# A change to a kernel

A Trainium2 kernel in raw Bass. Each change is traced through the code before it is run; then its result is given, and at the end why.

## The inputs

From the reference program:

~~~python
D_MODEL = 1024
BATCH = 1
SEQ = 256
DEPTH = 2
ATTN_HEADS = 8
ATTN_HEAD_DIM = 64
ATTN_WIDTH = ATTN_HEADS * ATTN_HEAD_DIM
IDX_HEADS = 4
IDX_HEAD_DIM = 64
MAX_TOPK = 256
Q_BLOCK = 128
HGRN_HEADS = 4
HGRN_KEY_DIM = 128
HGRN_VAL_DIM = 128
HGRN_F_WIDTH = HGRN_HEADS * HGRN_KEY_DIM
HGRN_WIDTH = HGRN_HEADS * HGRN_VAL_DIM
HGRN_CHUNK = 64
D_FF = -(-8 * D_MODEL // (3 * 256)) * 256
ROPE_THETA = 10000.0
EPS = 1e-6
IN_WIDTHS = (ATTN_WIDTH, ATTN_WIDTH, ATTN_WIDTH,
             IDX_HEADS * IDX_HEAD_DIM, IDX_HEAD_DIM, IDX_HEADS,
             HGRN_F_WIDTH, HGRN_F_WIDTH, HGRN_WIDTH, HGRN_WIDTH,
             D_MODEL, D_MODEL)
D_IN = sum(IN_WIDTHS)
DEPTH_2 = 1
D_MIX = D_MODEL
ATTN_WIDTH_2 = D_MIX // 2
HEAD_DIM = 64
N_HEADS = ATTN_WIDTH_2 // HEAD_DIM
CONV_WIDTH = D_MIX - ATTN_WIDTH_2
CONV_GROUPS = CONV_WIDTH // HEAD_DIM
CONV_K = 31
D_IN_2 = 3 * ATTN_WIDTH_2 + N_HEADS + 2 * CONV_WIDTH
D_FF_2 = int(math.ceil((8 * D_MODEL / 3) / 256) * 256)
def setup_inputs(seed=0):
    out = dict(first_inputs(seed))
    for name, value in second_inputs(seed + 1).items():
        if name != "x":
            out[name + "_2"] = value
    return out
def setup_inputs(seed=0):
    import zlib
    import numpy as np
    out = dict(_drawn_inputs(seed))
    spreads = {}
    factors = {'norm_mix': 4.07,
     'norm_ffn': 4.4,
     'q_norm': 8.0,
     'k_norm': 8.0,
     'hgrn_norm': 8.0,
     'hgrn_lower_bound': 6.234,
     'conv_b_2': 64.0,
     'conv_ln_g_2': 37.312,
     'conv_ln_b_2': 200.0,
     'mix_pre_g_2': 13.019,
     'mix_post_g_2': 34.224,
     'ffn_pre_g_2': 27.312,
     'ffn_post_g_2': 36.6,
     'ada_b_2': 4.0}
    for name, (base, spread) in spreads.items():
        noise = np.random.default_rng([zlib.crc32(name.encode()), seed]).standard_normal(out[name].shape)
        drawn = base * np.exp(spread * noise) if base else spread * noise
        out[name] = __import__('jax').numpy.asarray(drawn.astype(out[name].dtype))
    for name, factor in factors.items():
        out[name] = (out[name] * factor).astype(out[name].dtype)
    return out
~~~

## The kernel

This version passes the check below. Parts that the changes do not touch are left out, as marked.

~~~python
import math
from contextlib import ExitStack
import numpy as np
import concourse.bass as bass
from concourse import mybir
F32 = mybir.dt.float32
F32R = mybir.dt.float32r
I32 = mybir.dt.int32
U8 = mybir.dt.uint8
ALU = mybir.AluOpType
ACT = mybir.ActivationFunctionType
AX = mybir.AxisListType.X
P = 128
# ... lines 14 to 16 left out
KC = D // P
DH = 64
# ... lines 19 to 21 left out
RH = 4
CH = 64
FF = 2816
FS = FF // 256
CONV_K = 31
SCALE = DH ** -0.5
EPS = 1e-6
# ... lines 29 to 34 stand in the diff
COLS = {}
for _name, _n in (("norm_mix", 16), ("norm_ffn", 16), ("hgrn_norm", 2), ("lb", 8), ("mix_pre", 8), ("mix_post", 8),
                  ("ffn_pre", 8), ("ffn_post", 8), ("ada_b", 48), ("conv_b", 4), ("ln_g", 4), ("ln_b", 4),
                  ("c", 8), ("conv_w", 4 * CONV_K), ("b_f", 1)):
    COLS[_name] = (sum(n for _, n in COLS.values()), _n)
NPAR = sum(n for _, n in COLS.values())
CCOLS = {"ident": (0, 128), "vis": (128, 256), "inv": (384, 32), "eps": (416, 1)}
NCON = 417
W_AQ, W_AK, W_AV, W_IQ, W_IK, W_HQ, W_HF, W_HI, W_HG, W_GA, W_GB = (
# ... lines 44 to 46 left out
PADW = T + CONV_K - 1
def ffn_units(b):
    out = []
    for i in range(FS):
        out += [("gate", b, i, UC * i, UC), ("up", b, i, FF + UC * i, UC)]
        if i:
            out.append(("down", b, i - 1, 0, 0))
    out.append(("down", b, FS - 1, 0, 0))
    return out
def plan_units():
    units = []
    for b in range(2):
# ... lines 59 to 66 stand in the diff
    for name, w, kind in (("gate0", V_GATE, "fm"), ("val0", V_VAL, "fm"),
                          ("gate1", V_GATE + UC, "fm"), ("val1", V_VAL + UC, "fm"), ("f", V_F, "fm"),
                          ("q0", V_Q, "fm"), ("q1", V_Q + UC, "fm"), ("k0", V_K, "fm"), ("k1", V_K + UC, "fm"),
                          ("v0", V_V, "tm"), ("v1", V_V + UC, "tm")):
        units.append((kind, 2, name, w, UC if name != "f" else P))
    units += [("out", 2, j, UC * j, UC) for j in range(4)]
    units += ffn_units(2)
    return units
UNITS = plan_units()
# ... lines 76 to 85 stand in the diff
            n_ada += 1
        loads.append(("unit", m))
    return loads, {x: n for n, x in enumerate(loads)}
def dmas_of(load):
    return 2 if load[0] == "unit" and UNITS[load[1]][0] == "merge" else 1
LOADS, LOAD_OF = plan_raw()
LANDED = []
for _n, _x in enumerate(LOADS):
# ... lines 94 to 102 left out
    count, bank, last, out = {"act": 0, "dve": 0, "gu": 0}, 0, {}, []
# ... lines 104 to 118 left out
def build(nc, a, out):
    base = (nc.sbuf_base + 31) // 32 * 32
    def at(name, shape, dt, off_kb):
        return nc.alloc_sbuf_tensor_at(name, shape, dt, offset=base + int(off_kb * 1024))[:]
    raw = [at(f"raw{i}", [P, 2048], F32, 8 * i) for i in range(RAW)]
    wh = [at(f"w_hi{i}", [P, 2048], F32R, 48 + 8 * i) for i in range(SPL)]
    wl = [at(f"w_lo{i}", [P, 2048], F32R, 72 + 8 * i) for i in range(SPL)]
# ... lines 126 to 131 left out
    scr = at("scratch", [P, RH, T], F32, 124)
    rs = at("rstd", [P, T], F32, 128)
    q_tm = at("q_tm", [P, NT, 512], F32, 128)
    k_tm = at("k_tm", [P, NT, 512], F32, 132)
    hq = at("hgrn_q", [P, RH, T], F32, 128)
    hk = at("hgrn_k", [P, RH, T], F32, 132)
    qT = at("qT", [P, 4, T], F32, 136)
    kT = at("kT", [P, 4, T], F32, 140)
# ... lines 140 to 144 left out
    hg = at("hgrn_gate", [P, RH, T], F32, 148)
# ... lines 146 to 151 left out
    bcum = at("bcum", [P, RH, T], F32, 159)
    mdec = [at("decay0", [P, RH, T], F32, 163), at("decay1", [P, RH, T], F32, 120),
            at("decay2", [P, RH, T], F32, 136)]
    rso = at("rstd_o", [P, RH, T], F32, 163)
    prT = at("probsT", [P, H, NT, P], F32, 167)
    AT0 = at("AT0", [P, RH, T], F32, 167)
    AT1 = at("AT1", [P, RH, P], F32, 171)
# ... lines 159 to 162 left out
    ga = at("gate_a", [P, KC, T], F32, 183)
    gb = at("gate_b", [P, KC, T], F32, 191)
# ... lines 165 to 167 left out
    lbt = at("lb_tmp", [P, 4, RH], F32, 189)
# ... lines 169 to 198 left out
    lbs = small("lower_bound", [P, 2, RH])
    oml = small("one_minus_lb", [P, 2, RH])
# ... lines 201 to 212 left out
    eps = con[:, CCOLS["eps"][0]:CCOLS["eps"][0] + 1]
# ... lines 214 to 216 left out
    S = [nc.alloc_psum_tensor(f"stream{i}", [P, 512], F32)[:] for i in range(4)]
    A = [nc.alloc_psum_tensor(f"steps{i}", [P, 512], F32)[:] for i in range(4)]
# ... lines 219 to 222 left out
        def at(self, b, i=0):
            return self.sem, b * self.n + i + 1
# ... lines 225 to 229 left out
        def step(self):
            self.count += 1
            self.last = (self.sem, self.count)
            return self.sem, 1
        def mark(self, event):
            event.seen += 1
            self.last = (event.sem, event.seen)
            return event.sem, 1
# ... lines 238 to 250 left out
    ada_out = Event("ada_evacuated")
# ... lines 252 to 255 left out
    qk_sq, qk_ss, qk_rs, qk_rot, qk_t, qkT_set = (Event(n, k) for n, k in (
        ("qk_squares", 2), ("qk_sums", 2), ("qk_rstd", 2), ("qk_rotated", 2), ("qk_transposed", 4), ("qkT_set", 4)))
# ... lines 258 to 260 left out
    r_lf, r_k, r_dif, r_exp, r_m, r_lv, r_o, r_sq, r_var, r_rs, r_y, r_hi, r_lo, r_free = (
# ... lines 262 to 266 left out
    g_sig = Event("gates_set", 2)
# ... lines 268 to 278 left out
    def unit(b, name):
        return next(m for m, u in enumerate(UNITS) if u[1] == b and u[2] == name and u[0] in ("tm", "fm"))
    def ncols(m):
        return {"down": UC, "merge": UC}.get(UNITS[m][0], UNITS[m][4])
    def bank(m, i=0):
        return S[BANKS[m][0][i]]
    def evacuated(m):
        return evac[evac_engine(UNITS[m])], BANKS[m][2]
# ... lines 287 to 294 left out
    def load(sp, n):
        what, i = LOADS[n]
        slot, done = raw[n % RAW], landed[n % RAW]
        if n >= RAW:
            kind, j = LOADS[n - RAW]
            sp.wait_ge(split_lo if kind == "unit" else ada_done, j + 1)
        if what == "ada":
            sp.dma_start(slot.rearrange("p (k n) -> p k n", n=UC), block_cols(a["ada_w_2"], 0, UC * i, UC))\
# ... lines 303 to 305 left out
        if kind == "merge":
            half = slot.rearrange("p (k n) -> p k n", n=UC)
# ... lines 308 to 313 left out
        else:
            src = {"tm": "w_in", "fm": "w_in", "out": "w_out", "gate": "w_ffn_in", "up": "w_ffn_in"}[kind]
# ... lines 316 to 332 left out
    def _(pe):
        cur = [0]
        ada = [0, 0]
        def three(dst, w_h, w_l, x_h, x_l, start, stop):
            pe.matmul(dst, w_h, x_h, start=start, stop=False, skip_group_check=True)
            pe.matmul(dst, w_h, x_l, start=False, stop=False, skip_group_check=True)
            return pe.matmul(dst, w_l, x_h, start=False, stop=stop, skip_group_check=True)
        def stream(count, before=None):
            for _ in range(count):
# ... lines 342 to 346 left out
                hi = wh[m % SPL][:, 0:n_k * (2048 // n_k if kind == "down" else w)]
                lo = wl[m % SPL][:, 0:n_k * (2048 // n_k if kind == "down" else w)]
                hi = hi.rearrange("p (k n) -> p k n", k=n_k)
# ... lines 350 to 355 left out
                def ready(k):
                    for x in wait.pop(k, ()):
                        pe.wait_ge(*x)
                if kind == "tm":
                    for t in range(NT):
                        ts = slice(P * t, P * t + P)
                        for k in range(KC):
                            ready(k)
                            dst = bank(m)[:, UC * t:UC * t + w]
                            pe.matmul(dst, hh[:, k, ts], hi[:, k, :], start=k == 0, stop=False)
                            pe.matmul(dst, hl[:, k, ts], hi[:, k, :], start=False, stop=False)
                            mm = pe.matmul(dst, hh[:, k, ts], lo[:, k, :], start=False, stop=k == KC - 1)
                elif kind == "merge":
                    for half, (x_h, x_l) in enumerate(((ya_h, ya_l), (yh_h, yh_l))):
                        ready(4 * half)
                        for n in range(2):
                            for k in range(4):
                                ws = (slice(None), 4 * half + k, slice(P * n, P * n + P))
                                mm = three(bank(m, half)[:, T * n:T * n + T], hi[ws], lo[ws], x_h[:, k, :],
                                           x_l[:, k, :], k == 0, k == 3)
                elif kind == "down":
# ... lines 377 to 379 left out
                    for n in range(KC):
                        for k in range(2):
                            ws = (slice(None), k, slice(P * n, P * n + P))
                            mm = three(A[n // 2][:, T * (n % 2):T * (n % 2) + T], hi[ws], lo[ws], g_h[:, k, :],
                                       g_l[:, k, :], name == 0 and k == 0 and n % 2 == 0,
                                       name == FS - 1 and k == 1)
                else:
                    for n in range(w // P):
                        for k in range(KC):
# ... lines 389 to 393 left out
                            mm = three(bank(m)[:, T * n:T * n + T], hi[ws], lo[ws], x_h[:, kk, :], x_l[:, kk, :],
                                       k == 0, k == KC - 1)
                mm.then_inc(unit_done, 1)
        def modulation(n):
            if ada[1]:
                pe.wait_ge(*ada_out.at(0, ada[1] - 1))
            for j in range(n):
                i = ada[0]
                pe.wait_ge(ada_summed, i + 1)
                w = raw[LOAD_OF[("ada", i)] % RAW]
                for c in range(2):
                    mm = pe.matmul(A[3][:, 2 * j + c:2 * j + c + 1], w[:, P * c:P * c + P], ones[:, 0:1],
                                   start=True, stop=True)
                mm.then_inc(ada_done, 1)
                ada[0] += 1
            ada[1] += 1
# ... lines 410 to 430 left out
        def attend(b, qt, free):
            n_s = P * (qt + 1)
            qs = slice(P * qt, P * qt + P)
            for x in free:
                pe.wait_ge(*x)
            for n, h in enumerate(HEAD_ORDER):
                o = DH * (h % 2)
                dst = logit_bank(h)[:, 0:n_s]
                mm = pe.matmul(dst, qT[o:o + DH, h // 2, qs], kT[o:o + DH, h // 2, 0:n_s], start=True, stop=b < 2)
                if b == 2:
                    mm = pe.matmul(dst, ident[o:o + 8, o + h:o + h + 1].broadcast_to([8, P]), cumn[o:o + 8, 0:n_s],
                                   start=False, stop=True)
                if n % 2:
                    mm.then_inc(a_lg.sem, 1)
            yield
            pe.wait_ge(*a_ex.at(b, qt))
            n_t = 0
            for h in range(H):
                for s in range(qt + 1):
                    mm = pe.transpose(A[n_t // 4][:, P * (n_t % 4):P * (n_t % 4) + P], pr[:, h, P * s:P * s + P], ident)
                    n_t += 1
                    if n_t % 4 == 0:
                        mm.then_inc(a_pt.sem, 1)
            yield
            pv = A[2] if qt == 0 else A[0]
            for h in range(H):
                if h % (4 // (qt + 1)) == 0:
                    pe.wait_ge(*a_pte.at(b, (0, 2)[qt] + h // (4 // (qt + 1))))
                for s in range(qt + 1):
                    mm = pe.matmul(pv[:, DH * h:DH * h + DH], prT[:, h, s, :], v[:, s, DH * h:DH * h + DH],
                                   start=s == 0, stop=s == qt)
            mm.then_inc(a_pv.sem, 1)
            yield
            pe.wait_ge(*a_y.at(b, qt))
            dst = A[3] if qt == 0 else A[1]
            for c in range(4):
                mm = pe.transpose(dst[:, P * c:P * c + P], ytm[:, qt, P * c:P * c + P], ident)
            mm.then_inc(a_yt.sem, 1)
            yield
# ... lines 470 to 486 stand in the diff
                mm = pe.transpose(A[2][:, P * t:P * t + P], ikr[:, t, :], ident)
            mm.then_inc(i_t.sem, 1)
            stream(1)
            pe.wait_ge(*iT_set.upto(b))
            for qt in range(NT):
                n_s = P * (qt + 1)
# ... lines 493 to 496 left out
                    rows = slice(DH * (h % 2), DH * (h % 2) + DH)
                    mm = pe.matmul(banks[h % 2][:, T * (h // 2):T * (h // 2) + n_s],
                                   iqT[rows, h // 2, P * qt:P * qt + P], ikT[rows, 0:n_s], start=True, stop=True)
                mm.then_inc(s_mm.sem, 1)
            stream(2)
# ... lines 502 to 512 stand in the diff
            next(first)
            stream(1)
            pe.wait_ge(*evacuated(unit(b, "av1")))
# ... lines 516 to 521 stand in the diff
            next(second)
            stream(1)
# ... lines 524 to 529 stand in the diff
            for t in range(NT):
                for c in range(RH):
# ... lines 532 to 540 stand in the diff
                m = mdec[i % 3]
                for t in range(NT):
                    for c in range(RH):
                        x = m[:, c, P * t:P * t + P]
                        mm = pe.matmul(A[2 * ((i + 1) % 2) + t][:, P * c:P * c + P], x, x, start=True, stop=True)
                    mm.then_inc(r_lv.sem, 1)
            pe.wait_ge(*r_m.at(b, 7))
            pe.wait_ge(*r_free.at(b, 11))
            for c in range(RH):
# ... lines 550 to 555 stand in the diff
                dst = A[2 + c // 2][:, T * (c % 2):T * (c % 2) + T]
                pe.matmul(dst, v[:, 0, P * c:P * c + P], AT0[:, c, :], start=True, stop=False,
                          skip_group_check=True)
                mm = pe.matmul(dst[:, P:T], v[:, 1, P * c:P * c + P], AT1[:, c, :], start=False, stop=True,
# ... lines 560 to 585 stand in the diff
        next(first)
        next(first)
        second = attend(2, 1, [a_lo.at(2, 0)])
        for _ in range(4):
            next(second)
        pe.wait_ge(*a_lo.at(2, 1))
# ... lines 592 to 599 left out
        stream(1, {0: [a_lo.upto(2)], 4: [c_lo.at(0)]})
        stream(3)
# ... lines 602 to 606 left out
    def _(act):
        lane = Lane("act_lane")
# ... lines 609 to 614 left out
        def f(out_, in_, func, **kw):
            return act.activation(out_, in_, func, **kw)
        def split(m):
            if m >= len(UNITS):
                return
            ld = LOAD_OF[("unit", m)]
            act.wait_ge(landed[ld % RAW], LANDED[ld])
            if m >= SPL:
                act.wait_ge(unit_done, m - SPL + 1)
            n = 2048 if UNITS[m][0] in ("down", "merge") else KC * ncols(m)
            f(wh[m % SPL][:, 0:n], raw[ld % RAW][:, 0:n], ACT.Copy).then_inc(split_hi, 1)
        def tick(n=1):
            for _ in range(n):
                cur[0] += 1
                split(cur[0] - 1 + SPL)
        def here():
            return cur[0] - 1
        def emptied():
            lane.last = (evac["act"], BANKS[here()][2])
            return evac["act"], 1
        def unit_in(m=None):
            act.wait_ge(unit_done, (here() if m is None else m) + 1)
        def b2(m):
            return bank(m).rearrange("p (c t) -> p c t", c=2)
        def rstd(dst, src, n, ev_in, ev_out):
            act.wait_ge(*ev_in)
            f(dst, src, ACT.Ln, scale=1.0 / n, bias=eps[0:dst.shape[0], :]).then_inc(*lane.step())
            act.wait_ge(*lane.last)
            f(dst, dst, ACT.Exp, scale=-0.5).then_inc(*lane.mark(ev_out))
        def norm(ni, x_ready):
# ... lines 645 to 647 left out
            rstd(rs, A[0][:, 0:T], D, n_ms.at(ni), n_rs)
            for j in range(4):
                act.wait_ge(*n_hn.at(ni, j))
                f(hh[:, 2 * j:2 * j + 2, :], hn[:, 2 * j:2 * j + 2, :], ACT.Copy).then_inc(*lane.mark(n_hi))
        def post(i, src):
            for j in range(4):
                ins, ready, ev = src(j)
                act.wait_ge(*ready)
                ins_ = f(y2[:, 2 * j:2 * j + 2, :], ins, ACT.Copy)
                if ev is None:
                    ins_.then_inc(*lane.mark(y_copied))
                else:
                    ins_.then_inc(*ev)
                    lane.last = (ev[0], BANKS[UOUT[2] + j][2])
# ... lines 662 to 665 left out
            rstd(rs, A[0][:, 0:T], D, p_ms.at(i), p_rs)
        def attend(b, qt):
            n_s = P * (qt + 1)
            act.wait_ge(*a_mx.at(b, qt))
            for h in range(H):
                ins = f(pr[:, h, 0:n_s], pr[:, h, 0:n_s], ACT.Exp, scale=SCALE, bias=mx[:, qt, h:h + 1],
                        accum_out=den[:, qt, h:h + 1])
                if h == H - 1:
                    ins.then_inc(*lane.mark(a_ex))
                else:
                    ins.then_inc(*lane.step())
            yield
            n_b = 2 * (qt + 1)
            for i in range(n_b):
                act.wait_ge(*a_pt.at(b, (0, 2)[qt] + i))
                if qt == 0:
                    dst = prT[:, 4 * i:4 * i + 4, 0, :]
                else:
                    dst = prT[:, 2 * i:2 * i + 2, :, :].rearrange("p h s q -> p (h s) q")
                f(dst, A[i].rearrange("p (n q) -> p n q", n=4), ACT.Copy).then_inc(*lane.mark(a_pte))
            yield
            act.wait_ge(*a_yt.at(b, qt))
            src = (A[3] if qt == 0 else A[1]).rearrange("p (c q) -> p c q", c=4)
            f(ya_h[:, :, P * qt:P * qt + P], src, ACT.Copy).then_inc(*lane.mark(a_hi))
            yield
        def feed_forward(b):
            for i in range(FS):
                tick()
                unit_in()
                if i >= 2:
                    act.wait_ge(*f_gu.at(b, i - 2))
                f(sg[i % 2], bank(here()), ACT.Silu).then_inc(*emptied())
                tick()
                act.wait_ge(*f_gu.at(b, i))
                if i >= 2:
                    act.wait_ge(unit_done, UFF[b] + 3 * (i - 2) + 5)
                f(gu_h[i % 2].rearrange("p c t -> p (c t)"), gu, ACT.Copy).then_inc(f_hi.sem, 1)
# ... lines 703 to 706 left out
        def mixer(b, x_ready):
# ... lines 708 to 713 left out
            unit_in()
            f(iq, b2(here()), ACT.Copy).then_inc(*emptied())
            tick()
            unit_in()
            f(ikw[:, :, 0:IKW], b2(here())[:, :, 0:IKW], ACT.Copy).then_inc(*emptied())
            for j in range(2):
                tick()
                unit_in()
                f(q_tm[:, :, UC * j:UC * j + UC], b2(here()), ACT.Copy).then_inc(*emptied())
                if j == 0:
                    for i, (dst, src) in enumerate(((iqT.rearrange("p c t -> p (c t)"), A[1]), (ikT, A[2][:, 0:T]))):
                        act.wait_ge(*i_t.at(b, i))
                        f(dst, src, ACT.Copy).then_inc(*lane.mark(iT_set))
            act.wait_ge(*lane.last)
            f(qsq, q_tm, ACT.Square).then_inc(*lane.mark(qk_sq))
            for qt in range(NT):
# ... lines 730 to 733 left out
                for i in range(2):
                    src = (A[2 + i] if qt == 0 else A[i]).rearrange("p (c t) -> p c t", c=2)
                    ins = f(rel.rearrange("p (c i) t -> p i c t", i=2)[:, i, :, 0:n_s], src[:, :, 0:n_s], ACT.Relu,
                            scale=DH ** -0.5)
                    if i:
                        ins.then_inc(*lane.mark(s_relu))
                    else:
                        ins.then_inc(*lane.step())
                if qt == 0:
                    qk_rstd(b, 0)
            for j in range(2):
                tick()
                unit_in()
                f(k_tm[:, :, UC * j:UC * j + UC], b2(here()), ACT.Copy).then_inc(*emptied())
            act.wait_ge(*qk_ss.at(b, 0))
            act.wait_ge(*lane.last)
            f(qsq, k_tm, ACT.Square).then_inc(*lane.mark(qk_sq))
            for i in range(2):
                act.wait_ge(*qk_t.at(b, i))
                f(qT[:, 2 * i:2 * i + 2, :].rearrange("p c t -> p (c t)"), A[2 + i], ACT.Copy).then_inc(*lane.mark(qkT_set))
            qk_rstd(b, 1)
            for j in range(2):
# ... lines 756 to 767 stand in the diff
            first, second = attend(b, 0), attend(b, 1)
            next(first)
            tick()
            unit_in()
            f(hq[:, 0:2, :], b2(here()), ACT.Silu).then_inc(*emptied())
            next(first)
            tick()
            unit_in()
            f(hq[:, 2:4, :], b2(here()), ACT.Silu).then_inc(*emptied())
            tick()
# ... lines 778 to 820 stand in the diff
                f(hh[:, 2 * j:2 * j + 2, :].rearrange("p c t -> p (c t)"), mixa[j % 2], ACT.Copy).then_inc(*lane.mark(g_hi))
            tick(4)
            norm(2 * b + 1, lambda j: evacuated(UOUT[b] + j))
            feed_forward(b)
        def qk_rstd(b, i):
            rstd(qss[:, i, :], qss[:, i, :], DH, qk_ss.at(b, i), qk_rs)
        for m in range(SPL):
# ... lines 828 to 832 left out
        f(lbt[:, 0:2, :], lbt[:, 0:2, :], ACT.Exp).then_inc(*lane.mark(lb_exp))
# ... lines 834 to 836 left out
        for j in range(2):
            tick()
            unit_in()
            if j:
                act.wait_ge(*evacuated(unit(2, "val0")))
            f(sgate, b2(here()), ACT.Sigmoid).then_inc(*emptied())
            tick()
        tick()
        unit_in()
        z = bank(here())[0:8, 0:T]
        bf = pc("b_f")[0:8, :]
        f(lfa, z, ACT.Abs, bias=bf).then_inc(*lane.step())
        act.wait_ge(*lane.last)
        f(lfa, lfa, ACT.Exp, scale=-1.0).then_inc(*lane.step())
        act.wait_ge(*lane.last)
        f(lfa, lfa, ACT.Ln, bias=1.0).then_inc(*lane.mark(c_f))
        for dst in (qT, kT):
            for j in range(2):
                tick()
                unit_in()
                f(dst[:, 2 * j:2 * j + 2, :], b2(here()), ACT.Copy).then_inc(*emptied())
        for j in range(2):
            tick()
            unit_in()
            f(v[:, :, UC * j:UC * j + UC], b2(here()), ACT.Copy).then_inc(*emptied())
        for qt in range(NT):
            for _ in attend(2, qt):
                pass
        act.wait_ge(*c_ms.at(0))
        f(rs, A[0][:, 0:T], ACT.Copy, scale=1.0 / 512).then_inc(*lane.mark(c_mu))
        act.wait_ge(*c_cen.at(0))
        f(scr, cv, ACT.Square).then_inc(*lane.mark(c_sq))
        rstd(rs, A[1][:, 0:T], 512, c_var.at(0), c_rs)
        act.wait_ge(*c_aff.at(0))
        for c in range(4):
            ins = f(cv[:, c, :], cv[:, c, :], ACT.Silu, bias=pc("ln_b", c))
            ins.then_inc(*lane.mark(c_act)) if c == 3 else ins.then_inc(*lane.step())
        act.wait_ge(*lane.last)
        f(yh_h, cv, ACT.Copy).then_inc(*lane.mark(c_hi))
        post(0, lambda j: (b2(UOUT[2] + j), (unit_done, UOUT[2] + j + 1), (evac["act"], 1)))
# ... lines 877 to 880 left out
    def _(dve):
        lane = Lane("dve_lane")
# ... lines 883 to 885 left out
        def split(m):
            if m >= len(UNITS):
                return
            ld = LOAD_OF[("unit", m)]
            dve.wait_ge(split_hi, m + 1)
            if m >= SPL:
                dve.wait_ge(unit_done, m - SPL + 1)
            n = 2048 if UNITS[m][0] in ("down", "merge") else KC * ncols(m)
            tt(wl[m % SPL][:, 0:n], raw[ld % RAW][:, 0:n], wh[m % SPL][:, 0:n].bitcast(F32), ALU.subtract)\
                .then_inc(split_lo, 1)
            lane.last = (split_lo, m + 1)
        def tick(n=1):
            for _ in range(n):
                cur[0] += 1
                split(cur[0] - 1 + SPL)
        def here():
            return cur[0] - 1
        def unit_in(m=None):
            dve.wait_ge(unit_done, (here() if m is None else m) + 1)
        def emptied():
            lane.last = (evac["dve"], BANKS[here()][2])
            return evac["dve"], 1
        def norm(ni, g, shift=None):
            dve.wait_ge(*n_rs.at(ni))
            for k in range(KC):
                ins = stt(hn[:, k, :], xT[:, k, :], g(k), rs, ALU.mult, ALU.mult)
                if shift:
                    ins.then_inc(*lane.step())
                    dve.wait_ge(*lane.last)
                    ins = ts_(hn[:, k, :], hn[:, k, :], shift(k), None, ALU.add)
                ins.then_inc(*lane.mark(n_hn)) if k % 2 else ins.then_inc(*lane.step())
# ... lines 917 to 920 left out
        def modulation(n):
            dve.wait_ge(ada_done, n_ada[0] + n)
            flat = mod.rearrange("p j c -> p (j c)")[:, 2 * n_ada[0]:2 * (n_ada[0] + n)]
            tt(flat, A[3][:, 0:2 * n], pc("ada_b", 2 * n_ada[0], 2 * n), ALU.add).then_inc(*lane.mark(ada_out))
            n_ada[0] += n
# ... lines 926 to 944 left out
        def select(b, qt):
# ... lines 946 to 949 left out
            for h in range(IH):
# ... lines 951 to 953 left out
                else:
                    dve.wait_ge(*lane.last)
                    ins = stt(sc, rel[:, h, 0:n_s], w, sc, ALU.mult, ALU.add)
                    ins.then_inc(*lane.mark(s_used)) if h == IH - 1 else ins.then_inc(*lane.step())
# ... lines 958 to 971 left out
        def attend(b, qt, bias):
            n_s = P * (qt + 1)
            if qt:
                dve.wait_ge(*a_pt.at(b, 1))
            for n, h in enumerate(HEAD_ORDER):
                if n % 2 == 0:
                    dve.wait_ge(*a_lg.at(b, 4 * qt + n // 2))
                dve.tensor_tensor_reduce(pr[:, h, 0:n_s], logit_bank(h)[:, 0:n_s], bias,
                                            1.0, TAKEN, ALU.add, ALU.max, mx[:, qt, h:h + 1]).then_inc(*lane.step())
            dve.wait_ge(*lane.last)
            ts_(mx[:, qt, :], mx[:, qt, :], -SCALE, None, ALU.mult).then_inc(*lane.mark(a_mx))
            yield
            dve.wait_ge(*a_ex.at(b, qt))
            dve.reciprocal(den[:, qt, :], den[:, qt, :]).then_inc(*lane.step())
            dve.wait_ge(*lane.last)
            dve.wait_ge(*a_pv.at(b, qt))
            pv = A[2] if qt == 0 else A[0]
            tt(ytm[:, qt, :].rearrange("p (h d) -> p h d", h=H), pv.rearrange("p (h d) -> p h d", h=H),
                      den[:, qt, :].unsqueeze(2).broadcast_to([P, H, DH]), ALU.mult).then_inc(*lane.mark(a_y))
            yield
            dve.wait_ge(*a_hi.at(b, qt))
            src = (A[3] if qt == 0 else A[1]).rearrange("p (c q) -> p c q", c=4)
            qs = slice(P * qt, P * qt + P)
            tt(ya_l[:, :, qs], src, ya_h[:, :, qs].bitcast(F32), ALU.subtract).then_inc(*lane.mark(a_lo))
            yield
        def decay_arg(b, i):
            m = mdec[i % 3]
            if i < 7:
# ... lines 1000 to 1002 left out
                ref = bv[:, :, 0, h - 1:h].broadcast_to([P, RH * T // (2 * h), h])
# ... lines 1004 to 1007 left out
                tt(mv[:, :, 0, :], ref, bv[:, :, 0, :], ALU.subtract).then_inc(*lane.mark(r_dif))
            else:
                mv = m.rearrange("p c (n h) -> p c n h", h=CH)
                bv = bcum.rearrange("p c (n h) -> p c n h", h=CH)
                def last(n):
                    return bv[:, :, n, CH - 1:CH].broadcast_to([P, RH, CH])
# ... lines 1014 to 1018 left out
                tt(mv[:, :, 0, :], mv[:, :, 0, :], last(1), ALU.add).then_inc(*lane.mark(r_dif))
        def decay_mul(b, i):
            m = mdec[i % 3]
            h = LEVELS[i] if i < 7 else P
            dve.wait_ge(*r_exp.at(b, i))
# ... lines 1024 to 1026 left out
        def take(b, i):
            dve.wait_ge(*(r_free.at(b, 2 * i - 1) if i else r_diag.upto(b)))
            if i == 7:
                dve.wait_ge(*r_lv.at(b, 16))
                dve.tensor_copy(AT0[:, :, P:T], A[0].rearrange("p (c t) -> p c t", c=RH)).then_inc(*lane.mark(r_free))
                return
            for t in range(NT):
                dst = AT0[:, :, 0:P] if t == 0 else AT1
                dve.wait_ge(*r_lv.at(b, 2 + 2 * i + t))
                mask = msk[:, i, :].unsqueeze(1).broadcast_to([P, RH, P])
                dve.copy_predicated(dst, mask, A[2 * ((i + 1) % 2) + t].rearrange("p (c t) -> p c t", c=RH)).then_inc(*lane.mark(r_free))
        def feed_forward(b):
            for i in range(FS):
                tick()
                tick()
                unit_in()
                dve.wait_ge(evac["act"], BANKS[here() - 1][2])
# ... lines 1044 to 1046 left out
                tt(gu, bank(here()), sg[i % 2], ALU.mult).then_inc(*lane.mark(f_gu))
                dve.wait_ge(*f_hi.at(b, i))
                if i >= 2:
                    dve.wait_ge(unit_done, UFF[b] + 3 * (i - 2) + 5)
# ... lines 1051 to 1055 left out
        def mixer(b):
            norm(2 * b, lambda k: pc("norm_mix", 8 * b + k))
            if b == 0:
                setup_tables()
            for i in range(2):
                g = gqk[:, b, i, :].unsqueeze(1).broadcast_to([P, NT, DH])
                tt(tcos[:, i], cosT, g, ALU.mult).then_inc(*lane.step())
# ... lines 1063 to 1069 stand in the diff
            xs, rt = rotate(iq, IH, cosT, sinT)
            tt(xs, xs, rt, ALU.add).then_inc(*lane.mark(i_rot))
            tick()
            dve.wait_ge(*evacuated(unit(b, "ikw")))
            ts_(iwh, ikw[:, :, DH:IKW], IH ** -0.5, None, ALU.mult).then_inc(*lane.step())
            dve.wait_ge(*lane.last)
# ... lines 1076 to 1084 left out
            second = select(b, 1)
            next(second)
# ... lines 1087 to 1090 left out
            for _ in second:
# ... lines 1092 to 1094 left out
            first, second = attend(b, 0, sel[:, 0, 0:P]), attend(b, 1, sel[:, 1, :])
            dve.wait_ge(*lane.last)
            next(first)
            tick()
            dve.wait_ge(*evacuated(unit(b, "hf1")))
            if b == 0:
                dve.wait_ge(*lb_set.at(0))
            for c in range(RH):
                ts_(scr[:, c, :], scr[:, c, :], oml[:, b, c:c + 1], 1e-18, ALU.mult, ALU.max).then_inc(*lane.step())
                ins = ts_(hk[:, c, :], hk[:, c, :], oml[:, b, c:c + 1], None, ALU.mult)
                if c == RH - 1:
                    ins.then_inc(*lane.mark(r_k))
                else:
                    ins.then_inc(*lane.step())
            tick()
# ... lines 1110 to 1121 stand in the diff
                    s = slice(CH * n, CH * n + CH)
# ... lines 1123 to 1142 stand in the diff
                    stt(scr[:, c, :], A[2 + i][:, T * (c % 2):T * (c % 2) + T], pc("hgrn_norm", b),
                           rso[:, c, :], ALU.mult, ALU.mult).then_inc(*lane.step())
            dve.wait_ge(*lane.last)
            tt(scr, scr, hg, ALU.mult).then_inc(*lane.mark(r_y))
            dve.wait_ge(*r_hi.at(b))
            tt(yh_l, scr, yh_h.bitcast(F32), ALU.subtract).then_inc(*lane.mark(r_lo))
            dve.wait_ge(*g_sig.upto(b))
            for j in range(4):
                tick()
                unit_in()
                gs = slice(2 * j, 2 * j + 2)
                if j >= 2:
                    dve.wait_ge(*g_lo.at(b, j - 2))
                tt(mixa[j % 2], bank(here(), 0), ga[:, gs, :].rearrange("p c t -> p (c t)"), ALU.mult).then_inc(*lane.step())
                dve.wait_ge(*lane.last)
                tt(mixb, bank(here(), 1), gb[:, gs, :].rearrange("p c t -> p (c t)"), ALU.mult).then_inc(*emptied())
                dve.wait_ge(*lane.last)
                tt(mixa[j % 2], mixa[j % 2], mixb, ALU.add).then_inc(*lane.mark(g_mix))
# ... lines 1161 to 1173 stand in the diff
                x = xT[:, 2 * j:2 * j + 2, :].rearrange("p c t -> p (c t)")
                tt(x, A[j], x, ALU.add).then_inc(*lane.mark(x_new))
        def post(i, g):
            dve.wait_ge(*p_rs.at(i))
            for c in range(KC):
                if c % 2 == 0 and c:
# ... lines 1180 to 1206 left out
        def setup_rope():
# ... lines 1208 to 1220 left out
            for i, (dst, turn, add) in enumerate(((sinT[:, :, 32:64], 0.0, 0.0), (cosT[:, :, 0:32], 0.25, math.pi / 2))):
# ... lines 1222 to 1234 left out
                ins = ts_(dst, r, -math.pi * (1 - 1e-7), None, ALU.max)
                ins.then_inc(*lane.mark(rope_arg)) if i else ins.then_inc(*lane.step())
# ... lines 1237 to 1242 left out
        for m in range(SPL):
# ... lines 1244 to 1247 left out
        setup_rope()
        mixer(0)
        mixer(1)
        dve.wait_ge(*lane.last)
        ts_(gain[:, 0, :], mod[:, 1, :], 1.0, None, ALU.add).then_inc(*lane.step())
        dve.wait_ge(*lane.last)
# ... lines 1254 to 1260 stand in the diff
            tick(2)
            unit_in()
            m = here()
            dve.wait_ge(*evacuated(m - 1))
            ins = tt(upad[:, 2 * j:2 * j + 2, CONV_K - 1:PADW], bank(m).rearrange("p (c t) -> p c t", c=2), sgate,
                     ALU.mult)
            ins.then_inc(*emptied())
        tick()
        unit_in()
        m = here()
        dve.wait_ge(*c_f.at(0))
        ts_(lfm, bank(m)[0:8, 0:T], pc("b_f")[0:8, :], 0.0, ALU.add, ALU.min).then_inc(*emptied())
# ... lines 1273 to 1282 left out
        def conv(taps):
            for j in taps:
                for c in range(3):
# ... lines 1286 to 1289 left out
                    else:
                        dve.wait_ge(lane.sem, lane.count - 2)
                        ins = stt(cv[:, c, :], src, w, cv[:, c, :], ALU.mult, ALU.add)
                        last = j == CONV_K - 1 and c == 2
                        ins.then_inc(*(lane.mark(c_conv) if last else lane.step()))
# ... lines 1295 to 1297 left out
        for qt in range(NT):
            dve.wait_ge(*lane.last)
            for _ in attend(2, qt, vis[:, T - P * (qt + 1):T]):
# ... lines 1301 to 1311 left out
        for c in range(4):
            ins = stt(cv[:, c, :], cv[:, c, :], pc("ln_g", c), rs, ALU.mult, ALU.mult)
            ins.then_inc(*lane.mark(c_aff)) if c == 3 else ins.then_inc(*lane.step())
# ... lines 1315 to 1323 left out
    def _(pool):
        lane = Lane("pool_lane")
        pool.wait_ge(par_in, 80)
        pool.wait_ge(*cact_set.at(0))
        for i in range(sum(n for _, n in ADA_GROUPS)):
            ld = LOAD_OF[("ada", i)]
            pool.wait_ge(landed[ld % RAW], LANDED[ld])
            w = raw[ld % RAW].rearrange("p (k n) -> p k n", n=UC)
            pool.tensor_tensor(w, w, cact.unsqueeze(2).broadcast_to([P, KC, UC]), ALU.mult).then_inc(*lane.step())
# ... lines 1333 to 1338 left out
        pool.wait_ge(*evacuated(unit(2, "val1")))
        acc = cv[:, 3, :]
        for j in range(CONV_K):
# ... lines 1342 to 1349 left out
            ins = pool.tensor_tensor(acc, acc, cterm, ALU.add)
            ins.then_inc(c_pool.sem, 1) if j == CONV_K - 1 else ins.then_inc(*lane.step())
# ... lines 1352 to 1362 left out
def _constants():
# ... lines 1364 to 1371 left out
    for n, h in enumerate(LEVELS):
# ... lines 1373 to 1400 left out
~~~

## The check

Each version is built for the chip and then run in the instruction-level simulator with its race detector on. The run must end, and the outputs must be finite and agree with the reference within bounds. A version can fail by a data race, a semaphore race, a deadlock, NaN or inf, wrong values, a read of memory that it has not written, or a refusal by the build. The simulator fills memory that was never written with NaN and refuses most reads of bytes that still belong to an earlier tile.

## Change 1, to the kernel above

~~~diff
--- before.py
+++ after.py
@@ -29,6 +29,7 @@
 NEG = -1e30
 TAKEN = -3e38
 LEVELS = (1, 2, 4, 8, 16, 32, 64)
+LEVEL_UNITS = (1, 1, 1, 0, 1, 0, 0, 0)
 RAW = 6
 SPL = 3
 UC = 256
@@ -59,8 +60,10 @@
         units += [("tm", b, "iq", W_IQ, UC), ("tm", b, "ikw", W_IK, IKW)]
         for name, w, kind, n in (("aq", W_AQ, "tm", 2), ("ak", W_AK, "tm", 2), ("av", W_AV, "tm", 2),
                                  ("hf", W_HF, "fm", 2), ("hq", W_HQ, "fm", 2), ("hg", W_HG, "fm", 2),
-                                 ("ga", W_GA, "fm", 4), ("gb", W_GB, "fm", 4), ("hi", W_HI, "tm", 2)):
+                                 ("ga", W_GA, "fm", 2), ("hi", W_HI, "tm", 2)):
             units += [(kind, b, name + str(j), w + UC * j, UC) for j in range(n)]
+        units += [("fm", b, "ga" + str(j), W_GA + UC * j, UC) for j in (2, 3)]
+        units += [("fm", b, "gb" + str(j), W_GB + UC * j, UC) for j in range(4)]
         units += [("merge", b, j, UC * j, UC) for j in range(4)]
         units += [("out", b, j, UC * j, UC) for j in range(4)]
         units += ffn_units(b)
@@ -76,10 +79,10 @@
 U0 = {b: min(n for n, u in enumerate(UNITS) if u[1] == b) for b in range(3)}
 UOUT = {b: min(n for n, u in enumerate(UNITS) if u[:2] == ("out", b)) for b in range(3)}
 UFF = {b: min(n for n, u in enumerate(UNITS) if u[:2] == ("gate", b)) for b in range(3)}
-ADA_GROUPS = [(UFF[0], 6), (U0[1], 6), (UFF[1], 6), (U0[2], 6)]
+ADA_GROUPS = [(UOUT[0], 4), (UFF[0], 4), (U0[1], 4), (UOUT[1], 4), (UFF[1], 4), (U0[2], 4)]
 def plan_raw():
     loads, n_ada = [], 0
-    groups = {at + SPL: n for at, n in ADA_GROUPS}
+    groups = {at + 1: n for at, n in ADA_GROUPS}
     for m in range(len(UNITS)):
         for _ in range(groups.get(m, 0)):
             loads.append(("ada", n_ada))
@@ -470,17 +473,17 @@
         def feed_forward(b, extra):
             stream(1, extra)
             stream(1)
-            pe.wait_ge(*ada_out.at(0, (0, 2, 3)[b]))
+            pe.wait_ge(*ada_out.at(0, (1, 4, 5)[b]))
             stream(3 * FS - 2)
         def mixer(b):
             ni = 2 * b
             norm_sum(ni)
             if b == 1:
-                modulation(6)
+                modulation(4)
             stream(3, normed(ni))
             pe.wait_ge(*i_rot.at(b, 0))
             if b == 1:
-                pe.wait_ge(*ada_out.at(0, 1))
+                pe.wait_ge(*ada_out.at(0, 2))
             transposes([A[1]], iq, i_t, 2)
             pe.wait_ge(*i_rot.at(b, 1))
             for t in range(NT):
@@ -502,11 +505,11 @@
             pe.wait_ge(*qk_rot.at(b, 0))
             pe.wait_ge(*s_relu.at(b, 0))
             transposes([A[2], A[3]], q_tm, qk_t, 4)
-            stream(2)
+            stream(3)
             pe.wait_ge(*qk_rot.at(b, 1))
             pe.wait_ge(*s_relu.at(b, 1))
             transposes([A[0], A[1]], k_tm, qk_t, 4)
-            stream(2)
+            stream(1)
             first = attend(b, 0, [qkT_set.upto(b)])
             next(first)
             stream(1)
@@ -516,6 +519,7 @@
             next(first)
             stream(1)
             next(first)
+            stream(1)
             second = attend(b, 1, [a_lo.at(b, 0)])
             next(second)
             stream(1)
@@ -524,6 +528,7 @@
             next(second)
             stream(1)
             next(second)
+            stream(1)
             pe.wait_ge(*r_k.at(b))
             pe.wait_ge(*evacuated(unit(b, "hq1")))
             pe.wait_ge(*a_lo.at(b, 1))
@@ -532,9 +537,8 @@
                     mm = pe.matmul(A[t][:, P * c:P * c + P], hk[:, c, P * t:P * t + P], hq[:, c, P * t:P * t + P],
                                    start=True, stop=True)
                 mm.then_inc(r_lv.sem, 1)
-            stream(1)
             for i in range(7):
-                stream(1)
+                stream(LEVEL_UNITS[i])
                 pe.wait_ge(*r_m.at(b, i))
                 if i:
                     pe.wait_ge(*(r_diag.upto(b) if i == 1 else r_free.at(b, 2 * (i - 2) + 1)))
@@ -550,6 +554,7 @@
                 mm = pe.matmul(A[0][:, P * c:P * c + P], mdec[7 % 3][:, c, 0:P], mdec[7 % 3][:, c, P:T],
                                start=True, stop=True)
             mm.then_inc(r_lv.sem, 1)
+            stream(1)
             pe.wait_ge(*r_free.upto(b))
             pe.wait_ge(*evacuated(unit(b, "hi1")))
             for c in range(RH):
@@ -560,26 +565,28 @@
                                skip_group_check=True)
                 if c % 2:
                     mm.then_inc(r_o.sem, 1)
+            stream(1)
             for i in range(2):
                 pe.wait_ge(*r_sq.at(b, i))
                 pe.matmul(A[i][:, :], ones, scr[:, 2 * i:2 * i + 2, :].rearrange("p c t -> p (c t)"), start=True,
                           stop=True).then_inc(r_var.sem, 1)
             stream(1, {0: [a_lo.upto(b)], 4: [r_lo.at(b)]})
             stream(3)
+            modulation(4)
             stream(1, {2 * j: [g_lo.at(b, j)] for j in range(4)})
             stream(3)
             norm_sum(ni + 1)
-            modulation(6)
+            modulation(4)
             feed_forward(b, normed(ni + 1))
         pe.wait_ge(*ones_set.at(0))
         mixer(0)
         mixer(1)
         norm_sum(4)
-        modulation(6)
+        modulation(4)
         stream(5, normed(4))
         stream(6)
         pe.wait_ge(*c_cum.at(0))
-        first = attend(2, 0, [evacuated(unit(2, "k1")), ada_out.at(0, 3)])
+        first = attend(2, 0, [evacuated(unit(2, "k1")), ada_out.at(0, 5)])
         next(first)
         next(first)
         pe.wait_ge(*evacuated(unit(2, "v1")))
@@ -756,12 +763,13 @@
                 tick()
                 unit_in()
                 f(v[:, :, UC * j:UC * j + UC], b2(here()), ACT.Copy).then_inc(*emptied())
-            for i in range(2):
-                act.wait_ge(*qk_t.at(b, 2 + i))
-                f(kT[:, 2 * i:2 * i + 2, :].rearrange("p c t -> p (c t)"), A[i], ACT.Copy).then_inc(*lane.mark(qkT_set))
             for j in range(2):
                 tick()
                 unit_in()
+                for i in range(2 * (1 - j)):
+                    act.wait_ge(*qk_t.at(b, 2 + i))
+                    f(kT[:, 2 * i:2 * i + 2, :].rearrange("p c t -> p (c t)"), A[i], ACT.Copy)\
+                        .then_inc(*lane.mark(qkT_set))
                 act.wait_ge(*s_used.at(b, 1))
                 f(scr[:, 2 * j:2 * j + 2, :], b2(here()), ACT.Sigmoid).then_inc(*lane.step())
                 f(hk[:, 2 * j:2 * j + 2, :], b2(here()), ACT.Sigmoid, scale=-1.0).then_inc(*emptied())
@@ -778,43 +786,50 @@
             unit_in()
             f(hg[:, 0:2, :], b2(here()), ACT.Silu).then_inc(*emptied())
             next(first)
-            next(second)
             tick()
             unit_in()
             f(hg[:, 2:4, :], b2(here()), ACT.Silu).then_inc(*emptied())
             next(second)
-            for j in range(2):
+            def evac_copy(dst):
                 tick()
                 unit_in()
-                f(ga[:, 2 * j:2 * j + 2, :], b2(here()), ACT.Copy).then_inc(*emptied())
+                f(dst, b2(here()), ACT.Copy).then_inc(*emptied())
+            evac_copy(ga[:, 0:2, :])
             next(second)
+            evac_copy(ga[:, 2:4, :])
             act.wait_ge(*r_k.at(b))
             for c in range(RH):
                 ins = f(scr[:, c, :], scr[:, c, :], ACT.Ln, bias=lbs[:, b, c:c + 1])
-                ins.then_inc(*lane.mark(r_lf)) if c == RH - 1 else ins.then_inc(*lane.step())
-            order = [("ga", 2), ("ga", 3), ("gb", 0), ("gb", 1), ("gb", 2), ("gb", 3), ("hi", 0), ("hi", 1)]
+                ins.then_inc(*(lane.mark(r_lf) if c == RH - 1 else lane.step()))
+            evac_copy(v[:, :, 0:UC])
+            next(second)
+            evac_copy(v[:, :, UC:2 * UC])
             act.wait_ge(*r_dif.at(b, 0))
             f(mdec[0], mdec[0], ACT.Exp).then_inc(*lane.mark(r_exp))
-            for i, (w, j) in enumerate(order):
-                tick()
-                unit_in()
-                if w == "hi":
-                    f(v[:, :, UC * j:UC * j + UC], b2(here()), ACT.Copy).then_inc(*emptied())
-                else:
-                    f((ga if w == "ga" else gb)[:, 2 * j:2 * j + 2, :], b2(here()), ACT.Copy).then_inc(*emptied())
-                if i < 7:
-                    act.wait_ge(*r_dif.at(b, i + 1))
-                    f(mdec[(i + 1) % 3], mdec[(i + 1) % 3], ACT.Exp).then_inc(*lane.mark(r_exp))
-            act.wait_ge(*evacuated(unit(b, "gb3")))
-            for gate in (ga, gb):
-                f(gate, gate, ACT.Sigmoid).then_inc(*lane.mark(g_sig))
+            gates = [ga[:, 2 * j:2 * j + 2, :] for j in (2, 3)] + [gb[:, 2 * j:2 * j + 2, :] for j in range(4)]
+            for i in range(7):
+                if LEVEL_UNITS[i]:
+                    evac_copy(gates.pop(0))
+                act.wait_ge(*r_dif.at(b, i + 1))
+                f(mdec[(i + 1) % 3], mdec[(i + 1) % 3], ACT.Exp).then_inc(*lane.mark(r_exp))
+            act.wait_ge(*evacuated(unit(b, "ga3")))
+            f(ga, ga, ACT.Sigmoid).then_inc(*lane.mark(g_sig))
+            evac_copy(gates.pop(0))
             for i in range(2):
                 act.wait_ge(*r_o.at(b, i))
                 f(scr[:, 2 * i:2 * i + 2, :].rearrange("p c t -> p (c t)"), A[2 + i], ACT.Square).then_inc(*lane.mark(r_sq))
+            evac_copy(gates.pop(0))
+            halves = [rso[:, 2 * i:2 * i + 2, :].rearrange("p c t -> p (c t)") for i in range(2)]
             for i in range(2):
-                rstd(rso[:, 2 * i:2 * i + 2, :].rearrange("p c t -> p (c t)"), A[i], P, r_var.at(b, i), r_rs)
+                act.wait_ge(*r_var.at(b, i))
+                f(halves[i], A[i], ACT.Ln, scale=1.0 / P, bias=eps).then_inc(*lane.step())
+            act.wait_ge(*lane.last)
+            for i in range(2):
+                f(halves[i], halves[i], ACT.Exp, scale=-0.5).then_inc(*lane.mark(r_rs))
             act.wait_ge(*r_y.at(b))
             f(yh_h, scr, ACT.Copy).then_inc(*lane.mark(r_hi))
+            act.wait_ge(*evacuated(unit(b, "gb3")))
+            f(gb, gb, ACT.Sigmoid).then_inc(*lane.mark(g_sig))
             for j in range(4):
                 tick()
                 act.wait_ge(*g_mix.at(b, j))
@@ -1063,7 +1078,7 @@
                 tt(tsin[:, i, :, 0:32], sinT[:, :, 0:32], g[:, :, 32:64], ALU.mult).then_inc(*lane.step())
                 tt(tsin[:, i, :, 32:64], sinT[:, :, 32:64], g[:, :, 0:32], ALU.mult).then_inc(*lane.step())
             if b == 1:
-                modulation(6)
+                modulation(4)
             tick()
             dve.wait_ge(*evacuated(unit(b, "iq")))
             dve.wait_ge(*lane.last)
@@ -1110,12 +1125,11 @@
             next(first)
             tick()
             next(first)
+            tick()
             next(second)
-            tick()
-            tick()
+            tick(2)
             next(second)
             tick()
-            next(second)
             dve.wait_ge(*r_lf.at(b))
             for c in range(RH):
                 for n in range(T // CH):
@@ -1123,20 +1137,23 @@
                     dve.tensor_tensor_scan(bcum[:, c, s], ones[:, 0:CH], scr[:, c, s], 0.0, ALU.mult, ALU.add).then_inc(*lane.step())
             dve.wait_ge(*lane.last)
             decay_arg(b, 0)
+            next(second)
+            tick()
             for t in range(NT):
                 dve.wait_ge(*r_lv.at(b, t))
                 dst = AT0[:, :, 0:P] if t == 0 else AT1
                 tt(dst, A[t].rearrange("p (c t) -> p c t", c=RH),
                           ident.unsqueeze(1).broadcast_to([P, RH, P]), ALU.mult).then_inc(*lane.mark(r_diag))
             for i in range(8):
-                tick()
                 decay_mul(b, i)
+                tick(LEVEL_UNITS[i])
                 if i >= 2:
                     take(b, i - 2)
                 if i < 7:
                     decay_arg(b, i + 1)
             take(b, 6)
             take(b, 7)
+            tick(2)
             for i in range(2):
                 dve.wait_ge(*r_rs.at(b, i))
                 for c in range(2 * i, 2 * i + 2):
@@ -1161,13 +1178,14 @@
                 dve.wait_ge(*g_hi.at(b, j))
                 tt(hl[:, gs, :].rearrange("p c t -> p (c t)"), mixa[j % 2],
                           hh[:, gs, :].rearrange("p c t -> p (c t)").bitcast(F32), ALU.subtract).then_inc(*lane.mark(g_lo))
+            modulation(4)
             for j in range(4):
                 tick()
                 unit_in()
                 x = xT[:, 2 * j:2 * j + 2, :].rearrange("p c t -> p (c t)")
                 tt(x, bank(here()), x, ALU.add).then_inc(*emptied())
             norm(2 * b + 1, lambda k: pc("norm_ffn", 8 * b + k))
-            modulation(6)
+            modulation(4)
             feed_forward(b)
             unit_in()
             for j in range(4):
@@ -1254,7 +1272,7 @@
         tt(gain[:, 0, :], gain[:, 0, :], pc("mix_pre", 0, 8), ALU.mult).then_inc(*lane.step())
         dve.wait_ge(*lane.last)
         norm(4, lambda k: gain[:, 0, k:k + 1], lambda k: mod[:, 0, k:k + 1])
-        modulation(6)
+        modulation(4)
         dve.memset(upad[:, :, 0:CONV_K - 1], 0.0).then_inc(*lane.mark(pad_set))
         ts_(vis, vis, -NEG, None, ALU.add).then_inc(*lane.step())
         for j in range(2):
~~~

### Trace

1. The diff, in order.
   - `LEVEL_UNITS` sums to 4.
   - `plan_units`: `hi` moves ahead of ga2, ga3 and gb0..3.
   - `ADA_GROUPS`: six groups of 4, inserted at `at + 1`.
   - PE: `ada_out` indices, `modulation(4)` calls, stream counts around the transposes, attention and levels.
   - ACT: `kT` evacuation inside hf0; hg1 before the second softmax; ga, v and gb evacuations re-ordered; sigmoids split; two Ln before two Exp on `rso`.
   - DVE: `modulation(4)`, re-ordered ticks, and the scan plus `decay_arg(b, 0)` moved before the last `next(second)`.

2. Unit counts. Indices in a block: iq 0, ikw 1, aq 2-3, ak 4-5, av 6-7, hf 8-9, hq 10-11, hg 12-13, ga0/1 14-15, hi 16-17, ga2/3 18-19, gb 20-23, merge 24-27, out 28-31. PE: 3+1+2 = 6, then 3, 1, three singles (hq0, hq1, hg0), one new (hg1), three (ga0, ga1, hi0), one new (hi1), 4 in the levels, 1, 1: 24. ACT: hi1 is its 18th, four in the levels, two after: 24. DVE: the old tail was 1+2+1+8 = 12 ticks; the new tail is 1+1+2+1+1+4+2 = 12. All three agree.

3. Does `v` get overwritten while attention reads it? `evac_copy(v[:, :, 0:UC])` waits for unit 16. On PE, `stream(1)` for unit 16 follows the third `next(second)`, whose matmuls read `v`. The Trainium skill's TensorE page states that matmuls complete in program order, so unit 16's `unit_done` covers those reads. Unit 17 comes later still, and PE waits for `evacuated(unit(b, "hi1"))` before the final product. Closed.

4. Can `hk` (132 KB) hit `k_tm` (132 KB) while PE transposes it? In the hf loop, j = 0 gives `range(2)`: both `qk_t.at(b, 2+i)` waits precede the `hk` write. j = 1 gives `range(0)`. PE transposes k before hf1 and after hf0, and ACT waits only for hf0 beforehand. No cycle there.

5. Do the ticks deadlock in attention? DVE tick k splits unit k+2 and waits for `unit_done >= k`. Tick 13 waits for hg0, streamed after the first PV. Tick 14 waits for hg1, whose split was tick 11 and whose stream precedes the second logits. Ticks 15 and 16 wait for ga0 and ga1; ga1 follows PE's probability transposes, which need only ACT's exp. Tick 17 waits for hi0, split at tick 14 and streamed after PV, whose `a_pte` comes after ACT's ga0. `r_lf` comes after ga1 and `r_k`. Then `next(second)` waits for `a_hi`: ACT has hi0 evacuated, PE transposes `ytm`. Tick 18 waits for hi1, split at tick 15. Closed.

6. Levels. i = 0: DVE publishes r_m, then tick 19 waits for unit 18, which PE streams before its r_m wait. i = 2: tick 21 waits for unit 20; PE reaches it after level 1, which needs r_m(1) and r_diag only. i = 4: tick 22 waits for unit 21; level 3 before it needs `r_free` 3, given by `take(1)` at i = 3. ACT makes r_exp(4) at i = 3 without a unit. i = 7 reads `LEVEL_UNITS[7]` = 0. Ticks 23 and 24 wait for gb2 and gb3, both streamed after terms that DVE has already supplied. ACT evacuates gb2 before squaring, gb3 after. No cycle.

7. Ada loads. For UOUT[0] the order is unit 28, ada0-3, units 29, 30, 31, UFF, ada4-7. With `RAW` = 6, ada0 waits for the split of unit 23 and ada3 for that of 26; unit 29 waits for 27, unit 30 for 28; unit 31 waits for ada0's `ada_done`. ACT asks for unit 31 at its tick for unit 28, while PE modulates before streaming 28. DVE modulates before that tick. For UFF, ada7 waits for the split of unit 30, already made; UFF+3 waits for ada4, modulated before feed_forward. No cycle. U0 groups have the same shape.

8. Ada results. Modulations 0..5 fall at out0, ffn0, block 1, out1, ffn1, block 2. The waits (1, 4, 5), 2 and 5 match. The total is 24 blocks = 48 columns. At norm(4), five calls give 40 columns, covering mod rows 0 and 1. The extra write of `A[3]` at out: the previous reader is DVE's `stt` into `scr`, and the merge waits for `r_lo` at k = 4. The next modulation waits for `ada_out` of the last. Closed.

9. Sigmoids and rstd. `ga` sigmoid waits for ga3, `gb` for gb3; DVE waits for `g_sig.upto(b)`, both. Both Ln steps precede one wait for `lane.last`, the higher count; the Exps then read completed halves. `rso` shares 163 KB with mdec0, whose last PE read is level 6, long before `r_var`.

10. Early hf0. PE streams unit 8 before waiting for `qk_rot.at(b, 1)`, so PE needs DVE tick 6 before it can reach that wait. The ticks between ikw and the softmax are left out; this stays open.

11. Earlier writes. `bcum` (159) and `decay0` (163) are now written before DVE's wait for `a_hi`, while PE may still transpose `ytm`; hg1 at 150 KB is evacuated before `a_mx.at(b, 1)`, while DVE reads `sel[:, 1, :]`. Printed neighbours are clear: prT is 167-175, hg 148-152, bcum 159-163. The offsets of `ytm`, `sel`, `ya_h` are left out. An alias there would be a data race, but no printed line shows one.
   `ga` 183-191 comes after `a_mx`, and mdec2 on `qT` comes after all logits.

12. Weighing. Every printed count, wait and event index closes. The riskiest new access is hi0 into `v`, closed by PE order and `unit_done`. The residual risk lies in hidden aliases (a race) and in the hidden tick 6 (a deadlock). The forecast is a pass.

Verdict before the run: it passes the check (chance of passing: 71 in 100).

### Result

The version passed the check.

## Why change 1 passed

A near version failed with a data race:

~~~text
RaceCondition: Single-core race (core 0)
WRITE(hgrn_k_72) without proper synchronization with prior op READ(k_tm_70) which is DVE instruction #115, but this WRITE is only synchronized with DVE instructions through #114.
Prior Instruction I-11731 : DVE TensorTensor out=[dt.float32@rope_term_103_set:[[1024, 128], [64, 16], [1, 32]]] in=[dt.float32@k_tm_70_set+32:[[1024, 128], [64, 16], [1, 32]], dt.float32@qk_sin_133_set+128:[[256, 128], [64, 2], [0, 8], [1, 32]]] op=AluOpType.mult  update:S[dve_lane]++1
[cut]
~~~

From that version to this one:

~~~diff
--- before.py
+++ after.py
@@ -767,11 +767,11 @@
                 tick()
                 unit_in()
-                act.wait_ge(*s_used.at(b, 1))
-                f(scr[:, 2 * j:2 * j + 2, :], b2(here()), ACT.Sigmoid).then_inc(*lane.step())
-                f(hk[:, 2 * j:2 * j + 2, :], b2(here()), ACT.Sigmoid, scale=-1.0).then_inc(*emptied())
                 for i in range(2 * (1 - j)):
                     act.wait_ge(*qk_t.at(b, 2 + i))
                     f(kT[:, 2 * i:2 * i + 2, :].rearrange("p c t -> p (c t)"), A[i], ACT.Copy)\
                         .then_inc(*lane.mark(qkT_set))
+                act.wait_ge(*s_used.at(b, 1))
+                f(scr[:, 2 * j:2 * j + 2, :], b2(here()), ACT.Sigmoid).then_inc(*lane.step())
+                f(hk[:, 2 * j:2 * j + 2, :], b2(here()), ACT.Sigmoid, scale=-1.0).then_inc(*emptied())
             first, second = attend(b, 0), attend(b, 1)
             next(first)
~~~

The easiest place to break was the reuse of bytes at 132 KB, where `hk` and `k_tm` share an address. Before the change, the `kT` copies stood ahead of the whole hf loop; now they stand inside it. In the printed order, trip j = 0 runs `act.wait_ge(*qk_t.at(b, 2 + i))` for i = 0 and 1 before the first `hk` write. PE raises those counts after `pe.wait_ge(*qk_rot.at(b, 1))`, so the chain covers both PE's transposes and the DVE rotation that reads `k_tm`.

The near version put both sigmoids ahead of those waits. Its message names a WRITE of `hgrn_k` against a READ of `k_tm` by DVE instruction #115, a multiply with `qk_sin` into `rope_term`. The write was ordered only through #114. Only the order of those lines differs between the two versions.

The deciding rule comes from the message: a write over aliased bytes must be ordered after the last reader on the other engine. The moved units also hold: PE, ACT and DVE each handle 24 block units before the merges, and `LEVEL_UNITS` gives each engine four in the levels.

On a chip. No chip run of this version is shown, and a pass in the simulator leaves that open.

The trace in hindsight. The forecast was right. Step 4 decided it: it names the `hk`/`k_tm` alias and the two `qk_t` waits of trip j = 0. It speaks only of PE's transposes; the DVE rotation that the near message names is covered by the same waits through `qk_rot.at(b, 1)`, a link the step leaves out. Step 10 rested on left-out ticks and step 11 on left-out offsets of `ytm`, `sel` and `ya_h`. The pass settles both for the checker: no deadlock at hf0, and no race on the earlier `bcum`, `decay0` and hg1 writes.

To carry over. When evacuations are moved around a wait, list every buffer that shares the destination's address, and check that the wait standing before the first write covers the last reader on each engine, directly or through a chain such as `qk_rot` to `qk_t`.
